# A change to a kernel

A Trainium2 kernel in raw Bass. Each change is traced through the code before it is run; then its result is given, and at the end why.

## The inputs

From the reference program:

~~~python
D_MODEL = 1024
BATCH = 1
SEQ = 128
DEPTH = 2
DEC_BATCH = 1
DEC_SEQ = 256
PAST_LEN = 128
GRID_W = 64
EPS = 1e-6
CONV_CH = 512
CONV_WIDTH = 31
N_Q_HEADS = 8
N_KV_HEADS = 2
Q_PER_KV = N_Q_HEADS // N_KV_HEADS
HEAD_DIM = 128
Q_BLOCK = 128
ROPE_THETA = 10000.0
ATTN_WIDTH = N_Q_HEADS * HEAD_DIM
KV_WIDTH = N_KV_HEADS * HEAD_DIM
IN0_WIDTH = 2 * CONV_CH + ATTN_WIDTH + 2 * KV_WIDTH
OUT0_WIDTH = CONV_CH + ATTN_WIDTH
SPLIT0 = [CONV_CH, 2 * CONV_CH, 2 * CONV_CH + ATTN_WIDTH, 2 * CONV_CH + ATTN_WIDTH + KV_WIDTH]
RET_HEADS = 8
RET_DK = 128
RET_DV = 256
RET_CHUNK = 128
RET_QK_WIDTH = RET_HEADS * RET_DK
RET_V_WIDTH = RET_HEADS * RET_DV
IN1_WIDTH = 2 * RET_QK_WIDTH + 3 * RET_V_WIDTH
SPLIT1 = [RET_QK_WIDTH, 2 * RET_QK_WIDTH, 2 * RET_QK_WIDTH + RET_V_WIDTH, 2 * RET_QK_WIDTH + 2 * RET_V_WIDTH]
N_GROUPS = 4
EXPERTS_PER_GROUP = 4
N_EXPERTS = N_GROUPS * EXPERTS_PER_GROUP
EXPERT_FF = 512
TOP_K = 2
~~~

The reference program's inputs, by name, type and shape:

~~~text
x_prompt: float32 [1, 128, 1024]
x_sample: float32 [1, 256, 1024]
cache_k0: float32 [1, 2, 128, 128]
cache_v0: float32 [1, 2, 128, 128]
state_ret_fwd1: float32 [1, 8, 128, 256]
state_ret_bwd1: float32 [1, 8, 128, 256]
c: float32 [1, 1024]
c_ctx: float32 [1024]
norm_mix_g0: float32 [1024]
mod_w0: float32 [1024, 6144]
mod_b0: float32 [6144]
in_w0: float32 [1024, 2560]
conv_w0: float32 [31, 512]
conv_b0: float32 [512]
conv_norm_g0: float32 [512]
conv_norm_b0: float32 [512]
q_norm_g0: float32 [128]
k_norm_g0: float32 [128]
out_w0: float32 [1536, 1024]
norm_ffn_g0: float32 [1024]
moe_grp_w0: float32 [1024, 4]
moe_grp_b0: float32 [4]
moe_rtr_w0: float32 [4, 1024, 4]
moe_rtr_b0: float32 [4, 4]
moe_w_gate0: float32 [16, 1024, 512]
moe_w_up0: float32 [16, 1024, 512]
moe_w_down0: float32 [16, 512, 1024]
norm_mix_g1: float32 [1024]
mod_w1: float32 [1024, 6144]
mod_b1: float32 [6144]
in_w1: float32 [1024, 8192]
ret_decay_fwd1: float32 [8]
ret_decay_bwd1: float32 [8]
out_w1: float32 [2048, 1024]
norm_ffn_g1: float32 [1024]
moe_grp_w1: float32 [1024, 4]
moe_grp_b1: float32 [4]
moe_rtr_w1: float32 [4, 1024, 4]
moe_rtr_b1: float32 [4, 4]
moe_w_gate1: float32 [16, 1024, 512]
moe_w_up1: float32 [16, 1024, 512]
moe_w_down1: float32 [16, 512, 1024]
final_norm_g: float32 [1024]
~~~

## The kernel

This version passes the check below. Parts that the changes do not touch are left out, as marked.

~~~python
from contextlib import ExitStack
import numpy as np
import concourse.bass as bass
from concourse import mybir
F32 = mybir.dt.float32
I32 = mybir.dt.int32
U32 = mybir.dt.uint32
ALU = mybir.AluOpType
ACT = mybir.ActivationFunctionType
AX = mybir.AxisListType.X
P = 128
D = 1024
KD = D // P
TT = 3
NT = TT * P
# ... lines 16 to 22 stand in the diff
PAD = TAPS // 2
MODW, MODS = 2048, 4
CTX0 = PAD
# ... lines 26 to 29 left out
QH, KH, HD = 8, 2, 128
# ... lines 31 to 33 left out
NG, EG, NE = 4, 4, 16
PAIRS = NE // 2
FF = 512
CAP = 64
OVC = CAP // 2
OVS = (NT - CAP) // OVC
# ... lines 40 to 44 left out
BIG = 1e30
C_ID, C_ONE, C_IOTA, C_UPPER = 0, 128, 256, 320
C_DF, C_DB, C_MF, C_MB = 448, 576, 704, 832
# ... lines 48 to 54 stand in the diff
STEP_CHUNK = {"q": 0, "k": 2, "v": 4, "f": 8, "b": 12}
def plan_retention():
    def jobs(*steps):
        return [("job", s, t) for s in steps for t in range(TT)]
# ... lines 59 to 91 left out
STREAM, PLACE = [], []
# ... lines 93 to 106 left out
def plan_stream():
# ... lines 108 to 111 left out
    use = [("mod", 0, c) for c in range(MODS)] + [("in", 0, 0), ("in", 0, 1)]
# ... lines 113 to 118 left out
    for key in first:
# ... lines 120 to 124 left out
    for kind, step, _ in RET:
        key = ("in", 1, step) if kind == "job" else ("out", 1, step) if kind == "out" else None
        if key and key not in seen:
# ... lines 128 to 147 left out
GLU_BANK = ((6, 1, 2, 3), (0, 4, 5, 7))
SECOND_BANKS = ((5, 6), (3, 4), (7, 5))
BACK = ((0, 0), (1, 0), (0, 1), (2, 0), (1, 1), (2, 1))
# ... lines 151 to 160 stand in the diff
PLAIN = ("q0",)
STEPS1 = [st for kind, st, t in RET if kind == "job" and t == 0 and st not in PLAIN]
PAIR_NO = {st: n for n, st in enumerate(STEPS1)}
# ... lines 164 to 179 left out
def backbone_kernel(nc, x_in, cst, par, fgain, cache_k, cache_v, st_in, mod_w, in_w, out_w, w_gate,
                    w_up, w_down, y_out, new_k, new_v, st_out):
    with ExitStack() as ctx:
        def sb(name, shape, dt=F32):
            return ctx.enter_context(nc.sbuf_tensor(name, shape, dt))[:]
        def sem(name):
            return ctx.enter_context(nc.semaphore(name))
        PS = ctx.enter_context(nc.psum_tensor("PS", [P, 8, 512], F32))
        ring = sb("ring", [P, NRING * SLOT])
        x = sb("x", [P, TT, D])
        hT = sb("hT", [P, KD, NT])
        gate_row = sb("gate_row", [P, 2, D])
        C = sb("C", [P, C_ALL])
        V = sb("V", [P, V_ALL])
# ... lines 194 to 196 left out
        stat = sb("stat", [P, 64])
# ... lines 198 to 200 left out
        brow = sb("brow", [P, PAIRS], I32)
        AREA = LOW + 2 * SLOT
        area = sb("area", [P, AREA])
        ident, ones = C[:, C_ID:C_ID + P], C[:, C_ONE:C_ONE + P]
        eps = C[:, C_EPS:C_EPS + 1]
        iota_cap = C[:, C_IOTA:C_IOTA + CAP]
        iota4 = C[:, C_IOTA4:C_IOTA4 + 4]
# ... lines 208 to 224 left out
        hd = [nc.dram_tensor(f"hd{l}", [NT, D], F32).ap() for l in range(2)]
        yd = nc.dram_tensor("yd", [YROWS + OVS * UROWS, D], F32).ap()
        m = cutter((area, LOW))
        ysb, sgate, rs, key, lg = m(D), m(FF), m(10, TT), m(TT, 16), m(TT, 20)
# ... lines 229 to 236 stand in the diff
        parts = ysb[:, 0:NT].rearrange("p (a b) -> p a b", a=TT)
        diag_f = G.rearrange("p a b -> p (a b)").rearrange("p (c k j) -> p c k j", c=2, k=KD)
        hc = cutter((hT.rearrange("p a b -> p (a b)"), KD * NT))
        gT, gT_ov, y_ov = hc(KD, P), hc(KD, P), hc(D)
        over = y_ov[:, 0:TT * NE * OVS].rearrange("p (a b) -> p a b", b=OVS)
        more = y_ov[:, 512:512 + PAIRS * OVS].rearrange("p (a b) -> p a b", b=OVS)
# ... lines 243 to 286 left out
        par_loaded, x_loaded, cache_loaded = sem("par_loaded"), [sem(f"x_loaded{t}") for t in range(TT)], sem("cache_loaded")
        ring_loaded = [sem(f"ring_loaded{i}") for i in range(NSLOT + 1)]
        cond_ready, mod_mm, mod_copied, mod_col_mm, mod_ready, gain_ready = map(sem, (
            "cond_ready", "mod_mm", "mod_copied", "mod_col_mm", "mod_ready", "gain_ready"))
        sumsq, rms, xn_ready, xnT_mm, hT_dve, hT_act, x_ready = map(sem, (
            "sumsq", "rms", "xn_ready", "xnT_mm", "hT_dve", "hT_act", "x_ready"))
        diag_ready, gate_mm, gate_copied, proj_mm, out_slot, out_mm, out_add = map(sem, (
            "diag_ready", "gate_mm", "gate_copied", "proj_mm", "out_slot", "out_mm", "out_add"))
        sig_done, glu_done, qk_copied, qk_sq, qk_rms, qk_ready, qkT_mm, qkT_copied = map(sem, (
            "sig_done", "glu_done", "qk_copied", "qk_sq", "qk_rms", "qk_ready", "qkT_mm", "qkT_copied"))
        s_mm, s_max, exp_done, pr_ready, prT_mm, prT_copied, o_mm, o_copied, kv_out = map(sem, (
            "s_mm", "s_max", "exp_done", "pr_ready", "prT_mm", "prT_copied", "o_mm", "o_copied", "kv_out"))
        pad_zero, conv_pool, conv_dve, ln_mm, ln_var, ln_std, z_ready, zT_mm, aT_ready = map(sem, (
            "pad_zero", "conv_pool", "conv_dve", "ln_mm", "ln_var", "ln_std", "z_ready", "zT_mm", "aT_ready"))
        router_part, router_copied = sem("router_part"), sem("router_copied")
        router_mm, route_d, route_e, mem_ready, rank_mm, counts_ready, hback_mm, h_copied = map(sem, (
            "router_mm", "route_d", "route_e", "mem_ready", "rank_mm", "counts_ready", "hback_mm", "h_copied"))
        sel_ready, idx_mm, idx_ready, h_stored, gath_mm, gath_copied, egate_mm, eup_mm, silu_done, hid_ready = map(sem, (
            "sel_ready", "idx_mm", "idx_ready", "h_stored", "gath_mm", "gath_copied", "egate_mm", "eup_mm", "silu_done",
            "hid_ready"))
# ... lines 307 to 312 stand in the diff
        yd_filled, combined, selw_ready, selT_mm, selT_copied, y_gated, scat_mm, x_added = map(sem, (
            "yd_filled", "combined", "selw_ready", "selT_mm", "selT_copied", "y_gated", "scat_mm", "x_added"))
        g_loaded = [sem("g_loaded0"), sem("g_loaded1")]
        y1_back, y2_back = ([sem(f"y{i}_back{t}") for t in range(TT)] for i in (1, 2))
        expert_free = [sem("gate_free"), sem("up_free"), sem("down_free")]
        ov_pe, ov_act, ov_dve, ov_key, ov_stored = map(sem, ("ov_pe", "ov_act", "ov_dve", "ov_key", "ov_stored"))
        ov_picks = sem("ov_picks")
        dec_ready, mask_exp, mask_ready, job_copied, rope_done, turn_mm, turn_copied = map(sem, (
            "dec_ready", "mask_exp", "mask_ready", "job_copied", "rope_done", "turn_mm", "turn_copied"))
        kd_ready, rA_mm, smask_ready, st1_ready, rB_mm, yr_ready, yr_sq, yr_rms, mix_ready = map(sem, (
            "kd_ready", "rA_mm", "smask_ready", "st1_ready", "rB_mm", "yr_ready", "yr_sq", "yr_rms", "mix_ready"))
        mixT_mm, mixT_copied, stout_ready, state_out = map(sem, ("mixT_mm", "mixT_copied", "stout_ready", "state_out"))
        st_loaded = [sem("st_loaded0"), sem("st_loaded1")]
        y_ready, y_stored, fg_loaded = sem("y_ready"), sem("y_stored"), sem("fg_loaded")
        dve_chain, pool_chain = sem("dve_chain"), sem("pool_chain")
# ... lines 328 to 335 left out
        def cols(t):
            return slice(t * P, (t + 1) * P)
# ... lines 338 to 341 left out
        def wslot(i):
            kind, _, c = STREAM[i]
            wide = kind == "out" or (kind == "moe" and c % 6 >= 4)
# ... lines 345 to 360 left out
        def _(sp):
# ... lines 362 to 388 left out
            sp.dma_start(V[:, :], par).then_inc(par_loaded, 16)
            sp.dma_start(C[:, :], cst).then_inc(par_loaded, 16)
            for i, (kind, l, c) in enumerate(STREAM):
# ... lines 392 to 405 left out
                else:
                    if c == 0:
                        sp.wait_ge(x_ready, TT * (2 * l + 1))
# ... lines 409 to 423 left out
        def _(pe):
# ... lines 425 to 431 left out
            def modulation(l, chunks):
                for c in chunks:
# ... lines 434 to 438 left out
                    for kk in range(2):
                        for j in range(4):
                            mm = pe.matmul(PS[32 * j:32 * j + 32, mod_bank(g), :], cond[:, 2 * part + kk, :],
                                           wslot(i)[:, kk, j * 512:j * 512 + 512], start=part == 0 and kk == 0,
                                           stop=part == MODS - 1 and kk == 1)
                    mm.then_inc(mod_mm, 1)
                    if part == 0 and c and (l, c) != (0, MODS):
                        columns(l, g - 1)
# ... lines 447 to 468 stand in the diff
                    for half in range(2):
                        pe.matmul(PS[:, banks[2 * c + half], :], ones,
                                  diags[s][:, c, 4 * half:4 * half + 4, :].rearrange("p a b -> p (a b)"),
                                  start=True, stop=True).then_inc(gate_mm, 1)
            def project(lhs, rhs, out, order=range(KD), first=False):
                for n, k in enumerate(order):
                    if first:
                        pe.wait_ge(hT_dve if k < 4 else hT_act, k % 4 + 1)
# ... lines 477 to 488 left out
            for n in range(3 * TT):
# ... lines 490 to 495 left out
                project(lambda k: hT[:, k, cols(n % TT)], lambda k: wslot(i)[:, k, :], PS[:, n % 3, :]).then_inc(proj_mm, 1)
# ... lines 497 to 594 left out
            def experts(l):
                s = 2 * l + 1
                norm_turn(s)
                for kk in range(2):
                    for j in range(4):
                        o = V_RW + 160 * l + 20 * (4 * kk + j)
                        mm = pe.matmul(PS[32 * j:32 * j + 32, 1, 0:NT], V[:, o:o + 32], hT[:, 4 * kk + j, :],
                                       start=kk == 0, stop=kk == 1)
                mm.then_inc(router_part, 1)
                pe.wait_ge(router_copied, l + 1)
                for t in range(TT):
# ... lines 606 to 626 stand in the diff
                def here(c):
                    i = INDEX[("moe", l, c)]
                    arrived(pe, i)
# ... lines 630 to 724 left out
                def pair(p):
                    g, direct = base + p, p >= DIRECT
                    a, b, c, _, e = unit_counts(l, p)
# ... lines 728 to 824 left out
            for ev in RET:
# ... lines 826 to 900 left out
                elif kind == "B":
# ... lines 902 to 907 left out
                    for t in range(TT):
                        own, state = ((6, None), (7, 3), (4, 5))[t]
# ... lines 910 to 930 left out
        def _(act):
            def mod_copies(l, chunks):
                for c in chunks:
                    if c % MODS == MODS - 1:
# ... lines 935 to 937 left out
                        act.activation(modrow[:, g % 2, :], PS[:, mod_bank(g), :], ACT.Copy).then_inc(mod_copied, 1)
            def preload(func):
                act.activation(stat[:, 62:63], eps, func)
            def norm_stats(s, t):
                if s and t == 0:
                    preload(ACT.Sqrt)
                if s == 0:
                    act.wait_ge(x_loaded[t], 16)
                else:
                    act.wait_ge(x_ready, TT * (s - 1) + t + 1)
# ... lines 948 to 953 stand in the diff
                act.wait_ge(gain_ready, (1, 2, 3, 3)[s])
                for i in range(4):
                    k = 4 + i
                    a = act.activation(hT[:, k, cols(t)], PS[:, turn_bank(s, t, 1), i * P:(i + 1) * P], ACT.Identity,
                                       bias=modc[:, l, shift + k, cnd(t):cnd(t) + 1], scale=gain[:, s, k, cnd(t):cnd(t) + 1])
                a.then_inc(hT_act, 1)
            def norm(s):
                for t in range(2):
# ... lines 962 to 968 stand in the diff
                b = FIRST_BANKS[1]
                act.wait_ge(xnT_mm, 2 * TT)
                act.wait_ge(gain_ready, 1)
                for i in range(4):
                    k, c = 4 + i, slice(i * P, (i + 1) * P)
                    act.activation(hT[:, k, 0:P], PS[:, b[0], c], ACT.Identity, bias=modc[:, 0, k, 0:1],
                                   scale=gain[:, 0, k, 0:1])
                    act.activation(hT[:, k, P:NT].rearrange("p (a b) -> p a b", a=2), PS[:, b[1]:b[2] + 1, c],
                                   ACT.Identity, bias=modc[:, 0, k, 1:2], scale=gain[:, 0, k, 1:2]).then_inc(hT_act, 1)
            def gate_copies(s, banks, rows=range(4)):
                for i in rows:
                    act.wait_ge(gate_mm, 4 * s + i + 1)
                    act.activation(gate_row[:, i // 2, (i % 2) * 512:(i % 2) * 512 + 512],
                                   PS[:, banks[i % len(banks)], :], ACT.Copy).then_inc(gate_copied, 1)
# ... lines 983 to 996 left out
            for b in range(CB):
                act.wait_ge(proj_mm, JOBS[(0, 1, b)])
                act.activation(sig[:, b, :], PS[:, GLU_BANK[1][b], 0:NT], ACT.Sigmoid).then_inc(sig_done, 1)
            for n in range(3 * TT):
# ... lines 1001 to 1006 left out
                for i in range(len(heads)):
                    a = act.activation(squares[:, i * HD:(i + 1) * HD], PS[:, n % 3, i * HD:(i + 1) * HD], ACT.Square,
                                       accum_out=stat[:, r + 8 + i:r + 9 + i])
# ... lines 1010 to 1013 left out
                act.activation(stat[:, r:r + len(heads)], stat[:, r + 8:r + 8 + len(heads)], ACT.Sqrt, bias=eps,
                               scale=1.0 / HD).then_inc(qk_rms, 1)
                act.wait_ge(qk_inv, n + 1)
                for i, hd in enumerate(heads):
                    a = act.activation(qk[:, t, hd, :], PS[:, n % 3, i * HD:(i + 1) * HD], ACT.Copy,
                                       scale=stat[:, r + i:r + i + 1])
# ... lines 1020 to 1042 left out
            for u in range(TT * QH + 3):
                if u < TT * QH:
# ... lines 1045 to 1047 left out
                    act.activation(pr[:, u % 3, 0:n], PS[:, 3 + u % 2, 0:n], ACT.Exp, bias=stat[:, 46 + u % 2:47 + u % 2],
                                   scale=HD ** -0.5, accum_out=stat[:, 48 + u % 2:49 + u % 2]).then_inc(exp_done, 1)
                    if u % 3 == 0:
                        mod_copies(1, [MODS + u // 3])
                if 2 <= u < TT * QH + 2:
# ... lines 1053 to 1055 left out
                    act.activation(prT[:, w % 2, 0:n], PS[:, 5 + w % 2, 0:n], ACT.Copy).then_inc(prT_copied, 1)
                if u >= 3 and (u - 3) % 4 == 3:
                    g = (u - 3) // 4
                    act.wait_ge(o_mm, g + 1)
                    act.activation(oT[:, 4 * (g % 2):4 * (g % 2) + 4, cols(g // 2)],
                                   PS[:, 7, :].rearrange("p (a b) -> p a b", a=4),
                                   ACT.Copy).then_inc(o_copied, 1)
            for t in range(TT):
                act.wait_ge(ln_var, t + 1)
                act.activation(stat[:, 58 + t % 2:59 + t % 2], stat[:, 57:58], ACT.Sqrt, bias=eps).then_inc(ln_std, 1)
            for t in range(TT):
                act.wait_ge(zT_mm, t + 1)
                for b in range(CB):
                    a = act.activation(aT[:, b, cols(t)], PS[:, (7, 6, 7)[t], b * P:(b + 1) * P], ACT.Silu,
                                       bias=V[:, V_CNB + b:V_CNB + b + 1], scale=V[:, V_CNG + b:V_CNG + b + 1])
                a.then_inc(aT_ready, 1)
            def experts(l):
                s = 2 * l + 1
                norm(s)
                act.wait_ge(router_part, l + 1)
# ... lines 1076 to 1082 stand in the diff
                act.wait_ge(route_d, 2 * l + 2)
                act.activation(rs[:, 6, :], rs[:, 5, :], ACT.Exp).then_inc(route_e, 1)
                base = PAIRS * l
                def copy2(dst, bank):
                    for half in range(2):
                        a = act.activation(dst[:, half * 512:half * 512 + 512], PS[:, bank + half, :], ACT.Copy)
                    return a
                def gathered(p):
                    for half in range(2):
                        act.wait_ge(gath_mm, 2 * (base + p) + half + 1)
                        act.activation(gT[:, 4 * half:4 * half + 4, :].rearrange("p a b -> p (a b)"), PS[:, 2 + half, :],
                                       ACT.Copy).then_inc(gath_copied, 1)
                def store(src, at, landed):
                    act.dma_start(yd[bass.ds(at, P), :], src).then_inc(landed, 16)
                def unit(p, a, b, at, stored, n, bound):
                    act.wait_ge(ov_pe, a + 1)
                    act.activation(gT_few.rearrange("p a b -> p (a b)"), PS[:, 2, :], ACT.Copy).then_inc(ov_act, 1)
# ... lines 1100 to 1109 left out
                    act.activation(hidT[:, 0:2, :].rearrange("p a b -> p (a b)"), PS[:, 4, 0:HALF], ACT.Copy).then_inc(ov_act, 1)
                    if p < DIRECT:
                        act.wait_ge(ov_pe, a + 5)
                        act.wait_ge(ov_stored, stored)
                        act.activation(y_ov[:, 0:512], PS[:, 5, :], ACT.Copy).then_inc(ov_act, 1)
# ... lines 1115 to 1121 left out
                def scale_back(t):
                    act.wait_ge(y1_back[t], 16 * (l + 1))
                    act.activation(y1[l][t], y1[l][t], ACT.Identity, scale=there[:, 0, t:t + 1]).then_inc(y1_scaled, 1)
                def pair(p):
                    g, direct = base + p, p >= DIRECT
                    a, b, c, o, _ = unit_counts(l, p)
# ... lines 1128 to 1141 left out
                    if direct:
                        act.wait_ge(selT_mm, d + 1)
                        act.activation(selT.rearrange("p a b -> p (a b)"), PS[:, 7, 0:NT], ACT.Copy).then_inc(selT_copied, 1)
                    act.wait_ge(hidT_mm, g + 1)
                    act.activation(hidT.rearrange("p a b -> p (a b)"), PS[:, 4, :], ACT.Copy).then_inc(hidT_copied, 1)
# ... lines 1147 to 1151 left out
                    else:
                        need(act, pair_stored, 16 * (DIRECT * l + p))
                        for half in range(2):
                            act.wait_ge(down_mm, 2 * g + half + 1)
                            act.activation(ysb[:, half * 512:half * 512 + 512], PS[:, 5 + half, :],
                                           ACT.Copy).then_inc(y_copied, 1)
# ... lines 1158 to 1222 left out
            for d in range(2):
                for h0, pc in ((0, (0, 1)[d]), (1, (2, 3)[d])):
                    act.activation(dec[:, h0, d * RH:(d + 1) * RH], lgam[:, d * RH:(d + 1) * RH], ACT.Exp,
                                   scale=C[:, C_POS + pc:C_POS + pc + 1])
# ... lines 1227 to 1233 left out
            for ev in RET:
# ... lines 1235 to 1275 left out
                elif kind == "B":
# ... lines 1277 to 1279 left out
                    for t in range(TT):
                        for d in range(2):
                            out = (spare if a == RH - 1 else mix, smask_v)[d][:, t, :]
                            i = act.activation(out, yr[:, t, d, :], ACT.Square,
                                               accum_out=stat[:, 16 + 2 * t + d:17 + 2 * t + d])
# ... lines 1285 to 1308 left out
        def _(pool):
# ... lines 1310 to 1366 left out
        def _(dve):
# ... lines 1368 to 1372 left out
            def link(ins):
                dve.wait_ge(dve_chain, mark(ins))
            def mod_columns(l, n, a, b, sites):
# ... lines 1376 to 1383 left out
                for s in sites:
                    scale = KD * (1 + 3 * (s % 2))
# ... lines 1386 to 1391 left out
            def scaled(s, t):
                dve.wait_ge(rms, TT * s + t + 1)
                link(dve.reciprocal(stat[:, 8 + t:9 + t], stat[:, 4 + t:5 + t]))
                if s == 4 and t == 0:
                    dve.wait_ge(fg_loaded, 16)
                if s < 4:
                    dve.tensor_scalar(xn[:, t, :], x[:, t, :], stat[:, 8 + t:9 + t], None, ALU.mult).then_inc(xn_ready, 1)
                else:
                    dve.scalar_tensor_tensor(h[:, t, :], x[:, t, :], stat[:, 8 + t:9 + t], fg, ALU.mult,
                                             ALU.mult).then_inc(y_ready, 1)
            def norm(s, ahead=0):
                l, shift = s // 2, 24 * (s % 2)
                def evac(t):
                    dve.wait_ge(xnT_mm, 2 * (TT * s + t) + 1)
                    for k in range(4):
                        i = dve.tensor_scalar(hT[:, k, cols(t)], PS[:, turn_bank(s, t, 0), k * P:(k + 1) * P],
                                              gain[:, s, k, cnd(t):cnd(t) + 1], modc[:, l, shift + k, cnd(t):cnd(t) + 1],
                                              ALU.mult, ALU.add)
                    i.then_inc(hT_dve, 1)
                for t in range(ahead, 2):
                    scaled(s, t)
                evac(0)
                scaled(s, 2)
                evac(1)
                evac(2)
# ... lines 1417 to 1477 left out
            for b in range(CB):
                dve.wait_ge(sig_done, b + 1)
                dve.wait_ge(proj_mm, JOBS[(0, 0, b)])
                val = PS[:, GLU_BANK[0][b], 0:NT]
# ... lines 1482 to 1486 left out
            for n in range(3 * TT):
# ... lines 1488 to 1494 left out
                dve.reciprocal(r, r).then_inc(qk_inv, 1)
# ... lines 1496 to 1526 left out
            for t in range(TT):
                dve.wait_ge(ln_mm, t + 1)
                link(dve.bn_stats(stat[:, 16:22], PS[:, 6 + t % 2, :]))
                dve.bn_aggr(stat[:, 56:58], stat[:, 16:22]).then_inc(ln_var, 1)
                dve.wait_ge(ln_std, t + 1)
                link(dve.reciprocal(stat[:, 60:61], stat[:, 58 + t % 2:59 + t % 2]))
                dve.tensor_scalar(z[:, t, :], PS[:, 6 + t % 2, :], stat[:, 56:57], stat[:, 60:61],
                                  ALU.subtract, ALU.mult).then_inc(z_ready, 1)
            dve.wait_ge(gate_copied, 4)
            for i in range(6):
# ... lines 1537 to 1539 left out
                o = (0, 1, 2, 3, 4, 2)[i] * 512
                part = tm[:, o:o + 512]
                link(dve.tensor_tensor(part, PS[:, i, :], gate_row[:, cnd(t), s], ALU.mult))
# ... lines 1543 to 1593 stand in the diff
                    places = iota_cap.unsqueeze(1).unsqueeze(1).to_broadcast([P, TT, 2, CAP])
                    return dve.tensor_tensor(dst.rearrange("p t (e c) -> p t e c", e=2), keys, places, ALU.is_equal)
                def weighted(p, pick):
                    o = 2 * (p - DIRECT)
                    pick = pick.rearrange("p t (e c) -> p t e c", e=2)
                    return dve.tensor_tensor(pick, pick, wl[:, :, o:o + 2].unsqueeze(3).to_broadcast([P, TT, 2, CAP]), ALU.mult)
# ... lines 1600 to 1606 left out
                def more_picks(p, count, step):
                    keys = key[:, :, 2 * p:2 * p + 2]
                    dve.tensor_scalar(keys, keys, -float(step), None, ALU.add).then_inc(ov_key, 1)
                    dve.wait_ge(ov_key, count)
                    dve.tensor_tensor(sel_ov[:, :, 0:UROWS].rearrange("p t (e c) -> p t e c", e=2),
                                      keys.unsqueeze(3).to_broadcast([P, TT, 2, OVC]),
                                      iota_cap[:, 0:OVC].unsqueeze(1).unsqueeze(1).to_broadcast([P, TT, 2, OVC]),
                                      ALU.is_equal).then_inc(ov_picks, 1)
                def token_rows(p):
                    dve.wait_ge(idx_mm, 2 * l + p - DIRECT + 1)
                    dve.tensor_copy(idx[:, p:p + 1], PS[:, 7, p:p + 1]).then_inc(idx_ready, 1)
                picks(0, sel).then_inc(sel_ready, 1)
# ... lines 1619 to 1624 stand in the diff
                                       steps.unsqueeze(1).to_broadcast([P, PAIRS, OVS]), ALU.is_gt))
                link(dve.tensor_reduce(pre, more, AX, ALU.add))
                link(dve.tensor_tensor(tri, pre.unsqueeze(1).to_broadcast([P, PAIRS, PAIRS]),
                                       C[:, C_TRI:C_TRI + PAIRS * PAIRS].rearrange("p (a b) -> p a b", a=PAIRS), ALU.mult))
                link(dve.tensor_reduce(pre, tri, AX, ALU.add))
# ... lines 1630 to 1644 stand in the diff
                                           ALU.mult))
                    link(dve.tensor_reduce(there[:, c, :], em[:, :, 0:kept], AX, ALU.add))
                    link(dve.tensor_tensor(there[:, c, :], there[:, c, :], rs[:, 8 + c, :], ALU.mult))
                    link(dve.tensor_tensor(wl2 if c else wl, em[:, :, kept:NE],
                                           rs[:, 8 + c, :].unsqueeze(2).to_broadcast([P, TT, 4]), ALU.mult))
# ... lines 1650 to 1669 left out
                def pair(p):
                    g, direct, last = base + p, p >= DIRECT, p == PAIRS - 1
                    a, b, c, _, e = unit_counts(l, p)
# ... lines 1673 to 1698 left out
                    if p == DIRECT:
                        dve.wait_ge(gate_copied, 4 * s + 4)
                        dve.wait_ge(pair_stored, 16 * DIRECT * (l + 1))
                        dve.wait_ge(ov_stored, 32 * OVS * DIRECT * (l + 1) + 16)
# ... lines 1703 to 1788 left out
            dve.tensor_tensor(hsum[:, 2], hsum[:, 0], a11, ALU.subtract).then_inc(hsum_ready, 1)
            dve.wait_ge(hsum_ready, 3)
            dve.tensor_tensor(hsum[:, 3], a12, hsum[:, 2], ALU.subtract).then_inc(hsum_ready, 1)
# ... lines 1792 to 1795 left out
            def roped(ev):
                _, a, b = ev
                src = (qtok if a[0] == "q" else ktok)[:, b, :].rearrange("p (a b) -> p a b", a=4)
                need(dve, rope_done, ROPE_NO[ev] - 1)
                rope(rtmp[:, 0, :].rearrange("p (a b) -> p a b", a=4), rtmp[:, 1, :].rearrange("p (a b) -> p a b", a=4),
                     src, 4, C[:, C_COS + P * (b - 1):C_COS + P * b],
                     C[:, C_SIN + P * (b - 1):C_SIN + P * b]).then_inc(rope_done, 1)
            def pair_sums(a, b):
                m = PAIR_NO[a]
                if b == 0:
# ... lines 1806 to 1810 left out
                    low, high = w[:, 0:4, :], w[:, 4:8, :]
                    for j, (u, v) in enumerate(((low[:, :, HALF:], low[:, :, 0:HALF]), (high[:, :, HALF:], low[:, :, HALF:]),
# ... lines 1813 to 1815 left out
                        dve.tensor_tensor(term[:, j], u, v, ALU.subtract).then_inc(term_ready, 1)
# ... lines 1817 to 1837 left out
            ahead = {0: ("job", "f1", 1), 1: ("job", "b1", 2), 2: ("job", "v2", 1), 3: ("job", "b2", 1), 4: ("A", 5, 0),
# ... lines 1839 to 1843 left out
            for ev in order:
# ... lines 1845 to 1854 left out
                elif kind == "out":
# ... lines 1856 to 1865 left out
                    if a == 3 and half:
                        i.then_inc(x_ready, 1)
                        dve.wait_ge(x_ready, 6 + t + 1)
# ... lines 1869 to 1874 stand in the diff
                    dve.wait_ge(rA_mm, 3 * a + 1)
                    dve.wait_ge(mask_ready, a + 1)
                    need(dve, yr_sq, a)
                    for d in range(2):
                        i = dve.tensor_tensor(smask[:, d, :, :], PS[:, 3, 0:NT].rearrange("p (a b) -> p a b", a=TT),
# ... lines 1880 to 1887 left out
                elif kind == "B":
                    need(dve, mix_ready, a)
                    for t in range(TT):
                        own, state = ((6, None), (7, 3), (4, 5))[t]
                        dve.wait_ge(rB_mm, TT * a + t + 1)
                        if t == 0:
                            dve.tensor_copy(yr[:, 0].rearrange("p a b -> p (a b)"), PS[:, own, :]).then_inc(yr_ready, 1)
# ... lines 1895 to 1900 left out
                        dve.tensor_tensor(yr[:, t].rearrange("p a b -> p (a b)"), yr[:, t].rearrange("p a b -> p (a b)"),
                                          PS[:, own, :], ALU.add).then_inc(yr_ready, 1)
# ... lines 1903 to 1915 left out
            for t in range(TT):
                scaled(4, t)
def shape_constants():
    c = np.zeros((P, C_ALL), np.float32)
# ... lines 1920 to 1926 stand in the diff
    c[:, C_MF:C_MF + P] = i[None, :] >= i[:, None]
    c[:, C_MB:C_MB + P] = i[:, None] >= i[None, :]
    tok = np.arange(2 * P)
    pos = np.stack([tok // 64, tok % 64]).astype(np.float32)
    freqs = (np.float32(10000.0) ** (-np.arange(32, dtype=np.float32) / np.float32(32))).astype(np.float32)
# ... lines 1932 to 1943 left out
    c[:, C_IOTA4:C_IOTA4 + 4] = np.arange(4)
    c[:, C_POS] = i + 1
    c[:, C_POS + 1] = P - i
    c[:, C_POS + 2] = P - 1 - i
    c[:, C_POS + 3] = i
# ... lines 1949 to 1955 stand in the diff
    c[:, C_TRI:C_TRI + PAIRS * PAIRS] = np.tril(np.ones((PAIRS, PAIRS)), -1).reshape(-1)
    return c
def kernel(**inputs):
# ... lines 1959 to 1982 left out
        return nc.dram_tensor(name, shape, _mybir.dt.from_np(_np.dtype("float32")), kind="ExternalOutput").ap()
# ... lines 1984 to 2002 left out
~~~

## The check

Each version is built for the chip and then run in the instruction-level simulator with its race detector on. The run must end, and the outputs must be finite and agree with the reference within bounds. A version can fail by a data race, a semaphore race, a deadlock, NaN or inf, wrong values, a read of memory that it has not written, or a refusal by the build. The simulator fills memory that was never written with NaN and refuses most reads of bytes that still belong to an earlier tile.

## Change 1, to the kernel above

~~~diff
--- before.py
+++ after.py
@@ -16,7 +16,7 @@
 SLOT = 4096
 NRING = 6
 NSLOT = 8
-LOW = 9100
+LOW = 9064
 CONV = 512
 CB = CONV // P
 TAPS = 31
@@ -48,7 +48,8 @@
 C_COS, C_SIN = 960, 1216
 C_SEL8, C_IOTA4, C_POS, C_EPS, C_SEL20 = 1472, 1480, 1484, 1488, 1490
 C_TOK, C_E64, C_STEP, C_LAND, C_TRI = 1510, 1513, 1529, 1539, 1559
-C_ALL = 1623
+C_DESC, C_EARLIER = 1623, 1627
+C_ALL = 1643
 V_MODB, V_NG, V_CB, V_CNG, V_CNB, V_CW, V_COND = 0, 96, 128, 132, 136, 140, 264
 V_RW, V_RB, V_DEC, V_QKG = 280, 600, 640, 656
 V_ALL = 912
@@ -151,10 +152,14 @@
 BACK_BANK = ((2, 3, 4, 7, 5, 6), (2, 3, 4, 7, 0, 1))
 FEW_BACK = ((1, 2), (2, 6), (0, 4))
 STEPS = ((5, 4, 1), (9, 4, 5))
+NORM_BANKS = {1: (6, 0, 2), 3: (6, 4, 2)}
+BACK_TO_H = (4, 6, 0)
 def turn_bank(s, t, half):
+    if s in NORM_BANKS:
+        return NORM_BANKS[s][t] + half
     if s == 0:
         return FIRST_BANKS[half][t]
-    return SECOND_BANKS[t][half] if s == 2 else 4 + 2 * (t % 2) + half
+    return SECOND_BANKS[t][half]
 def unit_counts(l, p):
     n, d = OVS * (PAIRS * l + p), OVS * (2 * l + max(p - DIRECT, 0))
     return [n * STEPS[0][i] + d * (STEPS[1][i] - STEPS[0][i]) for i in range(3)] + [n - d, (OVS + 1) * (PAIRS * l + p)]
@@ -229,8 +234,9 @@
         m(1776 - D - FF - 10 * TT - 36 * TT)
         h, G, hid, hidT = m(TT, D), m(2, D), m(FF), m(4, P)
         sel, sel_ov = m(TT, P), m(TT, P)
-        gd, ge, cd, oh, es, es2, o1, o2, ed = (m(TT, 4) for _ in range(9))
-        em, mem, ke = m(TT, 16), m(TT, 16), m(TT, 16)
+        gd, ge, cd, oh, es, o1, o2 = (m(TT, 4) for _ in range(7))
+        em, mem7, ke = m(TT, 16), m(2 * TT + 1, 16), m(TT, 16)
+        mem = mem7[:, TT:2 * TT, :]
         row, cntf, pre, brows = m(2, TT), m(PAIRS), m(PAIRS), m(NE)
         wl, wl2, there = m(TT, 4), m(TT, 4), m(2, TT)
         xn = h
@@ -307,6 +313,7 @@
         hidT_mm, hidT_copied, down_mm, y_copied, pair_stored, rows_ready, y1_scaled = map(sem, (
             "hidT_mm", "hidT_copied", "down_mm", "y_copied", "pair_stored", "rows_ready", "y1_scaled"))
         early_ready = sem("early_ready")
+        half_ready, half_sq = sem("half_ready"), sem("half_sq")
         qk_inv = sem("qk_inv")
         hsum_ready, term_ready, prod_mm, sums_done = map(sem, ("hsum_ready", "term_ready", "prod_mm", "sums_done"))
         prod_copied = sem("prod_copied")
@@ -447,22 +454,28 @@
                 if (l, chunks[-1]) in ((1, 11), (0, MODS - 1)):
                     columns(l, g)
             def norm_turn(s):
-                if s == 1:
-                    pe.wait_ge(x_ready, TT)
                 for t in range(TT):
                     turn_tile(s, t)
                 if s:
+                    pe.wait_ge(hT_dve, TT * s + 2)
+                    pe.wait_ge(hT_act, TT * s + 2)
+                    back_to_h(0)
                     pe.wait_ge(hT_dve, TT * s + 4)
                     pe.wait_ge(hT_act, TT * s + 4)
             def turn_tile(s, t):
                 pe.wait_ge(xn_ready, TT * s + t + 1)
                 for half in range(2):
-                    if t == 2 and s:
-                        pe.wait_ge(hT_act if half and s != 2 else hT_dve, TT * s + 2)
+                    if t == 2 and s == 2:
+                        pe.wait_ge(hT_dve, TT * s + 2)
                     for i in range(4):
                         k = 4 * half + i
                         mm = pe.transpose(PS[:, turn_bank(s, t, half), i * P:(i + 1) * P], xn[:, t, k * P:(k + 1) * P], ident)
                     mm.then_inc(xnT_mm, 1)
+            def back_to_h(t):
+                for half in range(2):
+                    for i in range(4):
+                        mm = pe.transpose(PS[:, BACK_TO_H[t] + half, i * P:(i + 1) * P], hT[:, 4 * half + i, cols(t)], ident)
+                    mm.then_inc(hback_mm, 1)
             def gate_rows(s, banks, chunks=range(2)):
                 for c in chunks:
                     pe.wait_ge(diag_ready, 2 * s + c + 1)
@@ -606,21 +619,12 @@
                     mm = pe.matmul(PS[:, 2, 20 * t:20 * t + 20], parts[:, t, :], C[:, C_SEL20:C_SEL20 + 20],
                                    start=True, stop=True)
                 mm.then_inc(router_mm, 1)
-                for t in range(TT):
-                    for half in range(2):
-                        if t == 2:
-                            pe.wait_ge(h_copied, 6 * l + half + 1)
-                        for i in range(4):
-                            mm = pe.transpose(PS[:, 4 + 2 * (t % 2) + half, i * P:(i + 1) * P],
-                                              hT[:, 4 * half + i, cols(t)], ident)
-                        mm.then_inc(hback_mm, 1)
+                back_to_h(1)
+                back_to_h(2)
                 pe.wait_ge(mem_ready, l + 1)
-                for t in range(TT):
-                    for v in range(t + 1):
-                        mm = pe.matmul(PS[:, 3, 16 * t:16 * t + 16], C[:, C_UPPER:C_UPPER + P] if v == t else ones,
-                                       mem[:, v, :], start=v == 0, stop=v == t)
-                for v in range(TT):
-                    mm = pe.matmul(PS[:, 3, 48:64], ones, mem[:, v, :], start=v == 0, stop=v == TT - 1)
+                for v in range(TT + 1):
+                    mm = pe.matmul(PS[:, 3, 0:64], ones if v else C[:, C_UPPER:C_UPPER + P],
+                                   mem7[:, TT - v:TT - v + 4, :].rearrange("p a b -> p (a b)"), start=v == 0, stop=v == TT)
                 mm.then_inc(rank_mm, 1)
                 pe.wait_ge(h_copied, 6 * l + 6)
                 base = PAIRS * l
@@ -948,6 +952,17 @@
                 act.activation(xn[:, t, :], x[:, t, :], ACT.Square, accum_out=stat[:, t:t + 1]).then_inc(sumsq, 1)
                 act.wait_ge(sumsq, TT * s + t + 1)
                 act.activation(stat[:, 4 + t:5 + t], stat[:, t:t + 1], ACT.Sqrt, bias=eps, scale=1.0 / D).then_inc(rms, 1)
+            def last_stats(s):
+                l = s // 2
+                act.wait_ge(half_ready, l + 1)
+                act.activation(xn[:, 2, 0:512], x[:, 2, 0:512], ACT.Square, accum_out=stat[:, 12:13]).then_inc(half_sq, 1)
+                act.wait_ge(half_sq, 2 * l + 1)
+                act.activation(stat[:, 13:14], stat[:, 12:13], ACT.Identity, bias=eps, scale=1.0 / D).then_inc(half_sq, 1)
+                act.wait_ge(x_ready, TT * s)
+                act.activation(xn[:, 2, 512:D], x[:, 2, 512:D], ACT.Square, accum_out=stat[:, 2:3]).then_inc(sumsq, 1)
+                act.wait_ge(half_sq, 2 * l + 2)
+                act.wait_ge(sumsq, TT * s + 3)
+                act.activation(stat[:, 6:7], stat[:, 2:3], ACT.Sqrt, bias=stat[:, 13:14], scale=1.0 / D).then_inc(rms, 1)
             def norm_evac(s, t):
                 l, shift = s // 2, 24 * (s % 2)
                 act.wait_ge(xnT_mm, 2 * (TT * s + t) + 2)
@@ -962,7 +977,10 @@
                     norm_stats(s, t)
                 if s == 2:
                     norm_evac(s, 0)
-                norm_stats(s, 2)
+                if s % 2:
+                    last_stats(s)
+                else:
+                    norm_stats(s, 2)
                 for t in range(s == 2, TT):
                     norm_evac(s, t)
             def first_evac():
@@ -1076,7 +1094,7 @@
                 act.activation(parts.rearrange("p a b -> p (a b)"), PS[:, 1, 0:NT], ACT.Copy).then_inc(router_copied, 1)
                 for i in range(6):
                     act.wait_ge(hback_mm, 6 * l + i + 1)
-                    act.activation(h[:, i // 2, (i % 2) * 512:(i % 2) * 512 + 512], PS[:, 4 + i % 4, :],
+                    act.activation(h[:, i // 2, (i % 2) * 512:(i % 2) * 512 + 512], PS[:, BACK_TO_H[i // 2] + i % 2, :],
                                    ACT.Copy).then_inc(h_copied, 1)
                 act.wait_ge(route_d, 2 * l + 1)
                 act.activation(ge, gd, ACT.Exp).then_inc(route_e, 1)
@@ -1543,51 +1561,48 @@
                 i = dve.tensor_tensor(x[:, t, s], x[:, t, s], part, ALU.add)
                 if half:
                     i.then_inc(x_ready, 1)
+                elif t == 2:
+                    i.then_inc(half_ready, 1)
                 else:
                     mark(i)
+                if t and not half:
+                    scaled(1, t - 1)
             def experts(l):
                 s = 2 * l + 1
-                norm(s, l)
+                norm(s, 2)
+                dve.memset(mem7[:, 0:TT, :], 0.0)
+                dve.memset(mem7[:, 2 * TT:, :], 0.0)
                 t4, t44 = [P, TT, 4], [P, TT, 4, 4]
-                row4 = iota4.unsqueeze(1).to_broadcast(t4)
                 def wide(i):
                     return rs[:, i, :].unsqueeze(2).to_broadcast(t4)
-                def first_max(val, low, hot):
-                    link(dve.tensor_scalar(cd, val, 0.0, 8.0, ALU.is_lt, ALU.mult))
-                    link(dve.tensor_tensor(cd, cd, row4, ALU.add))
-                    link(dve.tensor_reduce(rs[:, low, :], cd, AX, ALU.min))
-                    link(dve.tensor_tensor(hot, row4, wide(low), ALU.is_equal))
                 dve.wait_ge(router_mm, l + 1)
                 link(dve.tensor_tensor(lg, PS[:, 2, 0:60].rearrange("p (a b) -> p a b", a=TT),
                                        V[:, V_RB + 20 * l:V_RB + 20 * l + 20].unsqueeze(1).to_broadcast([P, TT, 20]), ALU.add))
                 link(dve.tensor_reduce(rs[:, 0, :], lg[:, :, 0:4], AX, ALU.max))
                 dve.tensor_tensor(gd, lg[:, :, 0:4], wide(0), ALU.subtract).then_inc(route_d, 1)
                 dve.wait_ge(route_d, 2 * l + 1)
-                first_max(gd, 1, oh)
+                desc = C[:, C_DESC:C_DESC + 4].unsqueeze(1).to_broadcast(t4)
+                earlier = C[:, C_EARLIER:C_EARLIER + 16].rearrange("p (e j) -> p e j", e=4).unsqueeze(1).to_broadcast(t44)
+                link(dve.scalar_tensor_tensor(cd, gd, 0.0, desc, ALU.is_equal, ALU.mult))
+                link(dve.tensor_reduce(rs[:, 1, :], cd, AX, ALU.max))
+                link(dve.tensor_tensor(oh, cd, wide(1), ALU.is_equal))
                 em4 = em.rearrange("p t (g e) -> p t g e", g=NG)
                 link(dve.tensor_tensor(em4, lg[:, :, 4:20].rearrange("p t (g e) -> p t g e", g=NG),
                                        oh.unsqueeze(3).to_broadcast(t44), ALU.mult))
                 link(dve.tensor_reduce(es, em.rearrange("p t (g e) -> p t e g", g=NG), AX, ALU.add))
-                link(dve.tensor_reduce(rs[:, 2, :], es, AX, ALU.max))
-                link(dve.tensor_tensor(ed, es, wide(2), ALU.subtract))
-                first_max(ed, 3, o1)
-                link(dve.scalar_tensor_tensor(es2, o1, -BIG, es, ALU.mult, ALU.add))
-                link(dve.tensor_reduce(rs[:, 4, :], es2, AX, ALU.max))
-                dve.tensor_tensor(rs[:, 5, :], rs[:, 4, :], rs[:, 2, :], ALU.subtract).then_inc(route_d, 1)
-                link(dve.tensor_tensor(ed, es2, wide(4), ALU.subtract))
-                first_max(ed, 3, o2)
-                link(dve.tensor_tensor(cd, o1, o2, ALU.add))
+                other, own = es.unsqueeze(2).to_broadcast(t44), es.unsqueeze(3).to_broadcast(t44)
+                ahead = ke.rearrange("p t (e j) -> p t e j", e=4)
+                dve.tensor_tensor(em4, other, own, ALU.is_gt)
+                link(dve.tensor_tensor(ahead, other, own, ALU.is_equal))
+                link(dve.tensor_tensor(ahead, ahead, earlier, ALU.mult))
+                link(dve.tensor_tensor(ahead, ahead, em4, ALU.add))
+                link(dve.tensor_reduce(cd, ahead, AX, ALU.add))
+                link(dve.tensor_scalar(o1, cd, 2.0, None, ALU.is_lt))
                 dve.tensor_tensor(mem.rearrange("p t (g e) -> p t g e", g=NG), oh.unsqueeze(3).to_broadcast(t44),
-                                  cd.unsqueeze(2).to_broadcast(t44), ALU.mult).then_inc(mem_ready, 1)
-                dve.wait_ge(route_e, 2 * l + 2)
-                link(dve.tensor_reduce(rs[:, 7, :], ge, AX, ALU.add))
-                link(dve.scalar_tensor_tensor(rs[:, 8, :], rs[:, 6, :], 1.0, rs[:, 7, :], ALU.add, ALU.mult))
-                link(dve.reciprocal(rs[:, 8, :], rs[:, 8, :]))
-                link(dve.tensor_tensor(rs[:, 9, :], rs[:, 6, :], rs[:, 8, :], ALU.mult))
+                                  o1.unsqueeze(2).to_broadcast(t44), ALU.mult).then_inc(mem_ready, 1)
                 dve.wait_ge(rank_mm, l + 1)
                 link(dve.scalar_tensor_tensor(key, PS[:, 3, 0:48].rearrange("p (a b) -> p a b", a=TT), 1.0, mem,
                                               ALU.add, ALU.mult))
-                link(dve.tensor_scalar(key, key, -1.0, None, ALU.add))
                 base = PAIRS * l
                 def picks(p, dst):
                     keys = key[:, :, 2 * p:2 * p + 2].unsqueeze(3).to_broadcast([P, TT, 2, CAP])
@@ -1619,6 +1634,11 @@
                 link(dve.tensor_reduce(cntf, PS[:, 3, 48:64].rearrange("p (a b) -> p a b", b=2), AX, ALU.max))
                 dve.tensor_copy(counts, cntf).then_inc(counts_ready, 1)
                 dve.wait_ge(counts_ready, l + 1)
+                for i, hot in enumerate((o1, o2)):
+                    link(dve.tensor_scalar(hot, cd, float(i), None, ALU.is_equal))
+                    link(dve.tensor_tensor(em[:, :, 4 * i:4 * i + 4], es, hot, ALU.mult))
+                    link(dve.tensor_reduce(rs[:, 2 + i, :], em[:, :, 4 * i:4 * i + 4], AX, ALU.add))
+                dve.tensor_tensor(rs[:, 5, :], rs[:, 3, :], rs[:, 2, :], ALU.subtract).then_inc(route_d, 1)
                 steps = C[:, C_STEP:C_STEP + OVS]
                 key48 = key.rearrange("p a b -> p (a b)")
                 link(dve.tensor_tensor(more, cntf.unsqueeze(2).to_broadcast([P, PAIRS, OVS]),
@@ -1630,15 +1650,20 @@
                 link(dve.scalar_tensor_tensor(brows.rearrange("p (a b) -> p a b", b=2),
                                               pre.unsqueeze(2).to_broadcast([P, PAIRS, 2]), float(UROWS),
                                               C[:, C_E64:C_E64 + NE].rearrange("p (a b) -> p a b", b=2), ALU.mult, ALU.add))
-                dve.tensor_copy(brow, brows.rearrange("p (a b) -> p a b", b=2)[:, :, 0])
+                dve.tensor_scalar(brow, brows.rearrange("p (a b) -> p a b", b=2)[:, :, 0], 1.0, None, ALU.add)
                 link(dve.tensor_tensor(over, key48.unsqueeze(2).to_broadcast([P, TT * NE, OVS]),
-                                       steps.unsqueeze(1).to_broadcast([P, TT * NE, OVS]), ALU.is_ge))
+                                       steps.unsqueeze(1).to_broadcast([P, TT * NE, OVS]), ALU.is_gt))
                 land = C[:, C_LAND:C_LAND + 2 * OVS].rearrange("p (e u) -> p e u", e=2)
                 over2 = over.rearrange("p (a e) u -> p a e u", e=2)
                 link(dve.tensor_tensor(over2, over2, land.unsqueeze(1).to_broadcast([P, TT * PAIRS, 2, OVS]), ALU.mult))
                 link(dve.tensor_reduce(ke.rearrange("p a b -> p (a b)"), over, AX, ALU.add))
                 link(dve.tensor_tensor(ke, ke, key, ALU.add))
                 link(dve.tensor_tensor(ke, ke, brows.unsqueeze(1).to_broadcast([P, TT, NE]), ALU.add))
+                dve.wait_ge(route_e, 2 * l + 2)
+                link(dve.tensor_reduce(rs[:, 7, :], ge, AX, ALU.add))
+                link(dve.scalar_tensor_tensor(rs[:, 8, :], rs[:, 6, :], 1.0, rs[:, 7, :], ALU.add, ALU.mult))
+                link(dve.reciprocal(rs[:, 8, :], rs[:, 8, :]))
+                link(dve.tensor_tensor(rs[:, 9, :], rs[:, 6, :], rs[:, 8, :], ALU.mult))
                 kept = 2 * DIRECT
                 for c, hot in ((0, o1), (1, o2)):
                     link(dve.tensor_tensor(em4, oh.unsqueeze(3).to_broadcast(t44), hot.unsqueeze(2).to_broadcast(t44),
@@ -1869,6 +1894,10 @@
                         if t == 1:
                             dve.wait_ge(state_out, 32 * RH)
                             scaled(3, 0)
+                    elif a == 3 and t == 2:
+                        i.then_inc(half_ready, 1)
+                        dve.wait_ge(half_ready, 2)
+                        scaled(3, 1)
                     else:
                         link(i)
                 elif kind == "A":
@@ -1920,7 +1949,7 @@
     i = np.arange(P)
     c[:, C_ID:C_ID + P] = np.eye(P)
     c[:, C_ONE:C_ONE + P] = 1
-    c[:, C_IOTA:C_IOTA + CAP] = np.arange(CAP)
+    c[:, C_IOTA:C_IOTA + CAP] = np.arange(1, CAP + 1)
     c[:, C_UPPER:C_UPPER + P] = i[:, None] < i[None, :]
     c[:, C_DF:C_DF + P] = np.maximum(i[None, :] - i[:, None], 0)
     c[:, C_DB:C_DB + P] = np.maximum(i[:, None] - i[None, :], 0)
@@ -1949,7 +1978,9 @@
     c[:, C_EPS] = EPS
     for t in range(TT):
         c[:, C_TOK + t] = t * P + i
-    c[:, C_E64:C_E64 + NE] = np.arange(NE) * CAP
+    c[:, C_E64:C_E64 + NE] = np.arange(NE) * CAP - 1
+    c[:, C_DESC:C_DESC + 4] = np.arange(4, 0, -1)
+    c[:, C_EARLIER:C_EARLIER + 16] = np.tril(np.ones((4, 4)), -1).reshape(-1)
     c[:, C_STEP:C_STEP + OVS] = CAP + np.arange(OVS) * OVC
     c[:, C_LAND:C_LAND + 2 * OVS] = OVC
     c[:, C_LAND] = CAP
~~~

### Trace

1. The hunks in order.
 - LOW goes from 9100 to 9064; C gains C_DESC and C_EARLIER, so C_ALL is 1643.
 - NORM_BANKS and BACK_TO_H are added, and `turn_bank` changes for s = 1 and 3.
 - The cutter drops `es2` and `ed`; `mem` becomes a view of `mem7`.
 - Semaphores `half_ready` and `half_sq` are added.
 - PE: `norm_turn` loses the x_ready wait and gains `back_to_h(0)`; `turn_tile`'s wait narrows to s = 2; the rank matmuls become four wide ones into bank 3.
 - ACT: `last_stats` is added; the copies into `h` read the BACK_TO_H banks.
 - DVE: `scaled(1, ...)` moves into the out-add loop, routing is rewritten, `key` becomes one-based, the weights are computed later, and `scaled(3,1)` moves into retention.
 - Constants: C_IOTA is 1..64, C_E64 is lowered by 1, and two new tables are filled.

2. Space in the cutter. The start through the filler is 1776. `h`, `G`, `hid`, `hidT` add 3072+2048+512+512, giving 7920. `sel` and `sel_ov` give 8688. Seven 12s are 84; `em`, `mem7`, `ke` are 48+112+48; then 38 and 30. The total is 9048, within 9064. C grows by 20 words and the area shrinks by 36, so SBUF use falls by 16 words per partition. Other layouts over the area are left out.

3. Rank matmuls. `mem7` rows 0..2 and 6 are zeroed by memset and rows 3..5 are `mem`.
 - v = 0 reads rows 3..6 against UPPER, giving U·m0, U·m1, U·m2, 0.
 - v = 1 reads rows 2..5 against ones, adding 0, m0, m1, m2.
 - v = 2 adds 0, 0, m0, m1.
 - v = 3 adds 0, 0, 0, m0.
 These are the old sums, in one accumulation group with start at v = 0. The memsets precede `mem_ready` on the same DVE queue, so every row is written before PE reads it.

4. Are ties and ranks in routing still right? `cd` is desc (4..1) where `gd` is 0, and its maximum picks the first index, as `first_max` did. `ahead[e,j]` is es[j] > es[e], plus equality times tril(-1), which is j < e. The sum `cd` is the rank, and `cd < 2` gives the two members. Later `cd == 0` and `cd == 1` give o1 and o2, and rs[2], rs[3] are the top two values. `ke` holds `ahead` only before its own later write, and `em4` is consumed before reuse. The values hold.

5. Is the shift by one consistent? `key` is (rank+1)·mem, so 0 for non-members; iota 1..64 matches ranks 0..63. `over` uses is_gt where is_ge stood. `brows` carries the -1, so `ke` = rank + base, and `brow` adds 1 back. In `more_picks`, key minus a step is matched with 1..32. Consistent on printed lines; any other reader of these constants lies in left-out code.

6. Does the moved exponent stall? DVE raises route_d to 2l+2 after counts_ready, which DVE raises itself. ACT's copies into `h` precede both route_d waits and depend only on hback_mm. DVE's rank_mm wait needs only mem_ready. No cycle.

7. Can `scaled(1, t-1)` inside the loop wait for itself? Lines 1537-1539, which set t and half, are left out. With banks i = 0..5 and t = i//2, half = i%2, `scaled(1,0)` runs at i = 2, needs rms ≥ 4, and ACT needs x_ready ≥ 1 from i = 1. `scaled(1,1)` runs at i = 4 and needs x_ready ≥ 2 from i = 3. That closes. Were the order BACK's, (1,0) would come before (0,1) and the loop would hang; nothing printed says it is BACK, and bank i with layer 0's half rows fits the plain order.

8. half_ready is 1 at s = 1 and 2 at s = 3. `last_stats` waits l+1, then half_sq 2l+1 and 2l+2, and x_ready 3 or 9. In retention, `scaled(3,1)` needs x_ready ≥ 8, raised at t = 1 before t = 2, half 0. The sum of halves goes through the Sqrt bias and scale correctly: half/D+eps plus half/D.

9. PSUM banks for s = 1. Tiles turn into (6,7), (0,1), (2,3). Tile 1 needs `xn_ready` 5, which follows DVE's reads of banks 0..4 in step 7's order. `back_to_h(0)` writes 4 and 5, after tile 2's `xn_ready`, which follows all six adds. No clash.

10. PSUM banks for s = 3. `NORM_BANKS[3]` is (6,4,2), so tile 1 sits in banks 4 and 5. `BACK_TO_H[0]` is 4, so `back_to_h(0)` also writes banks 4 and 5. Which wait lies between? PE waits `hT_dve, TT*s+2` and `hT_act, TT*s+2`, both 11.

11. What does 11 mean? `project(... first=True)` waits k%4+1, so s = 0 leaves 4 in each counter. Each later norm adds three: s = 1 ends at 7, s = 2 at 10. In s = 3, tile 0's evacuation makes 11, tile 1's makes 12, tile 2's makes 13, matching the final wait TT*s+4 = 13. So 11 covers only tile 0, in banks 6 and 7.

12. Does anything else hold PE until tile 1 is evacuated? PE's previous step, `turn_tile(3,2)`, waits `xn_ready` 12 from `scaled(s,2)`. DVE's order in `norm` is `evac(0)`, `scaled(s,2)`, `evac(1)`, so that event comes before DVE's read of bank 4. ACT runs `norm_evac(3,0)` then `norm_evac(3,1)`; hT_act 11 is raised by the first, leaving bank 5 unread by the second. The old t = 2 wait is gone for s = 3 and covered tile 0 only. Thus PE may write bank 4 while DVE reads it, and bank 5 while ACT reads it. The Trainium skill's PSUM page states that TensorE writing a bank and quadrant that VectorE or ScalarE reads is a collision which the hardware does not arbitrate.

13. The later banks: `back_to_h(1)` writes 6, 7 and `back_to_h(2)` writes 0, 1, after the wait at 13 and the router; bank 1's `parts` read is ordered by router_copied. ACT copies `h` tile 0 only after hback_mm. These are ordered.

14. Weighing: arithmetic, space and the new semaphores hold on the printed lines. The layer 1 write of banks 4 and 5 against `evac(1)` and `norm_evac(3,1)` has no ordering on any schedule. The expected result is a data race on PSUM, with wrong values only as its consequence; the unseen loop order in step 7 leaves a small chance of a hang first.

Verdict before the run: it fails with a data race (chance of passing: 5 in 100).

### Result

The version failed with a data race.

~~~text
PsumBankConflict: PSUM bank conflict (core 0): PE WRITE(PS) and the earlier DVE READ(PS) both use PSUM bank 4, partitions 0-31, and nothing orders them: the earlier instruction is DVE instruction #897 and engine PE is only synchronized with DVE instructions through #893.
Prior Instruction I-14798 : DVE TensorScalarPtr out=[dt.float32@hT_set+1280:[[3072, 128], [1, 128]]] in=[dt.float32@PS_set+2432:[[4096, 128], [1, 128]], dt.float32@gain_set+55:[[64, 128], [1, 1]], dt.float32@modc_set+151:[[192, 128], [1, 1]]] op0=AluOpType.mult reverse0=False op1=AluOpType.add reverse1=False apply_transpose=False is_tensor_scalar_addr=False is_scalar_tensor_tensor=False is_tensor_tensor_scan=False negate_second_output=False  update:S[hT_dve]++1
Current Instruction I-5559 :  PE Matmult wait:S[hT_act]>=11 out=[dt.float32@PS_set+2048:[[4096, 128], [1, 128]]] in=[dt.float32@C_set:[[1643, 128], [1, 128]], dt.float32@hT_set:[[3072, 128], [1, 128]]] start_tensor_calc=True stop_tensor_calc=True is_transpose=True tile_size=(128, 128) tile_position=(0, 0) 
~~~

## Trying a fix

Steps 10 to 12 found it: PE `Matmult` I-5559, the first transpose of `back_to_h(0)`, waits `hT_act>=11` and writes bank 4, which DVE I-14798 of `evac(1)` reads. DVE is ordered through #893, the reader is #897; ACT's bank 5 is alike.

~~~diff
--- before.py
+++ after.py
@@ -154,5 +154,5 @@
 STEPS = ((5, 4, 1), (9, 4, 5))
 NORM_BANKS = {1: (6, 0, 2), 3: (6, 4, 2)}
-BACK_TO_H = (4, 6, 0)
+BACK_TO_H = (6, 4, 0)
 def turn_bank(s, t, half):
     if s in NORM_BANKS:
~~~

`back_to_h(0)` now writes banks 6 and 7, whose tile 0 reads the waits at TT*s+2 already cover for s = 1 and 3. `back_to_h(1)` writes 4 and 5 only after TT*s+4, when tile 1 is evacuated. The router keeps 1 and 2, the ranks 3. ACT follows the same table, so counts and copy order stay. The remaining risk is a later layer 1 fault that this stop hid. Chance of passing: 88 in 100.

The patched version passed the check.

The run confirms that tile 0's return no longer meets an unordered read; it was not run on a chip. The patch cures the fault: banks 6 and 7 are the ones that tile 0's own evacuation frees, which is what the wait at `TT * s + 2` covers. No printed overlap is given up, and the early return stays. The swap also moves s = 1, which had no such clash; the same run covers both.

## Why change 1 failed

Before TensorE writes again to a PSUM bank and quadrant that VectorE or ScalarE reads, the write must be ordered after those reads, by a wait on their own semaphore or on a later event that follows them. Here neither `hT_dve` and `hT_act` at 11 nor `xn_ready` at 12 follows the reads of tile 1 in banks 4 and 5. The Trainium skill's PSUM page says that TensorE writing a bank and quadrant that VectorE reads is not arbitrated: if the two overlap on a chip, the collision error is raised and the read mostly returns wrong data. Before the change, every transpose back to `h` came after the wait for `TT * s + 4`.

The trace in hindsight. The forecast was right. Steps 10 to 12 decided it. The message confirms them for bank 4 and DVE; it does not name bank 5.

Step 9's "follows all six adds" rests on the left-out loop lines and on `scaled(s, 2)` following the loop. Step 7 assumed the plain order because the lines setting t and half are left out. The result settles its doubt: the run reached s = 3, beyond that loop, without a hang. Steps 4 and 5, on routing values, are not settled by the failure; the patched version keeps those lines and passed.

To carry over. When a transpose is moved ahead of the full evacuation wait, list the PSUM banks of every tile for each norm separately, and count which tile's evacuation the remaining semaphore value covers.
